# A change to a kernel

A Trainium2 kernel in Tile. Each change is traced through the code before it is run; then its result is given, and at the end why.

## The inputs

From the reference program:

~~~python
D_MODEL = 1024
BATCH = 1
SEQ = 1024
DEPTH = 1
GRID_W = 64
CTX_LEN = 256
N_FOURIER_GROUPS = 4
FOURIER_GROUP_DIM = 128
FOURIER_WIDTH = N_FOURIER_GROUPS * FOURIER_GROUP_DIM
DN_HEADS = 8
DN_HEAD_DIM = 128
DN_WIDTH = DN_HEADS * DN_HEAD_DIM
DN_CONV = 3
DN_CHUNK = 64
N_DIR = 2
N_BRANCH = 2
D_FF = 2816
FFN_CONV = 3
NORM_EPS = 1e-6
L2_EPS = 1e-6
OFF_F = 0
OFF_Q = OFF_F + FOURIER_WIDTH
OFF_K = OFF_Q + DN_WIDTH
OFF_V = OFF_K + DN_WIDTH
OFF_Z = OFF_V + DN_WIDTH
OFF_B = OFF_Z + DN_WIDTH
OFF_A = OFF_B + N_DIR * DN_HEADS
OFF_G = OFF_A + N_DIR * DN_HEADS
IN_WIDTH = OFF_G + N_BRANCH * D_MODEL
kernel_name = "hybrid_fourier_deltanet_convffn_dit"
_drawn_inputs = setup_inputs
def setup_inputs(seed: int = 0) -> dict:
    key = jax.random.key(seed)
    ks = jax.random.split(key, 24)
    nrm = lambda k, shape, scale: jax.random.normal(k, shape, jnp.float32) * scale
    gain = lambda k, n: 1.0 + nrm(k, (DEPTH, n), 0.02)
    x = nrm(ks[0], (BATCH, SEQ, D_MODEL), 1.0)
    c = nrm(ks[1], (BATCH, D_MODEL), 1.0)
    ctx = nrm(ks[2], (BATCH, CTX_LEN, D_MODEL), 1.0)
    c_ctx = nrm(ks[3], (D_MODEL,), 1.0)
    w_ada = nrm(ks[4], (DEPTH, D_MODEL, 6 * D_MODEL), 0.5 * D_MODEL ** -0.5)
    b_ada = nrm(ks[5], (DEPTH, 6 * D_MODEL), 0.01)
    norm_pre_mix = gain(ks[6], D_MODEL)
    norm_post_mix = gain(ks[7], D_MODEL)
    norm_pre_ffn = gain(ks[8], D_MODEL)
    norm_post_ffn = gain(ks[9], D_MODEL)
    w_in = nrm(ks[10], (DEPTH, D_MODEL, IN_WIDTH), D_MODEL ** -0.5)
    conv_qkv = nrm(ks[11], (DEPTH, DN_CONV, 3 * DN_WIDTH), DN_CONV ** -0.5)
    a_log = jnp.log(jax.random.uniform(ks[12], (DEPTH, N_DIR, DN_HEADS), jnp.float32, 1.0, 16.0))
    dt = jnp.exp(jax.random.uniform(ks[13], (DEPTH, N_DIR, DN_HEADS), jnp.float32,
                                    math.log(1e-3), math.log(1e-1)))
    dt_bias = dt + jnp.log(-jnp.expm1(-dt))
    dn_norm = gain(ks[14], DN_HEAD_DIM)
    w_fourier = nrm(ks[15], (DEPTH, FOURIER_WIDTH, D_MODEL), FOURIER_WIDTH ** -0.5)
    w_dn = nrm(ks[16], (DEPTH, DN_WIDTH, D_MODEL), DN_WIDTH ** -0.5)
    w_out = nrm(ks[17], (DEPTH, D_MODEL, D_MODEL), D_MODEL ** -0.5)
    w_up = nrm(ks[18], (DEPTH, D_MODEL, 2 * D_FF), D_MODEL ** -0.5)
    conv_ffn = nrm(ks[19], (DEPTH, FFN_CONV, FFN_CONV, D_FF), 1.0 / FFN_CONV)
    w_down = nrm(ks[20], (DEPTH, D_FF, D_MODEL), D_FF ** -0.5)
    return {"x": x, "c": c, "ctx": ctx, "c_ctx": c_ctx, "w_ada": w_ada, "b_ada": b_ada,
            "norm_pre_mix": norm_pre_mix, "norm_post_mix": norm_post_mix,
            "norm_pre_ffn": norm_pre_ffn, "norm_post_ffn": norm_post_ffn,
            "w_in": w_in, "conv_qkv": conv_qkv, "a_log": a_log, "dt_bias": dt_bias,
            "dn_norm": dn_norm, "w_fourier": w_fourier, "w_dn": w_dn, "w_out": w_out,
            "w_up": w_up, "conv_ffn": conv_ffn, "w_down": w_down}
def setup_inputs(seed=0):
    import zlib
    import numpy as np
    out = dict(_drawn_inputs(seed))
    spreads = {}
    factors = {'ctx': 7.279,
     'c_ctx': 8.0,
     'b_ada': 3.65,
     'norm_pre_mix': 6.765,
     'norm_post_mix': 8.0,
     'norm_pre_ffn': 23.582,
     'norm_post_ffn': 32.267,
     'dn_norm': 8.0}
    for name, (base, spread) in spreads.items():
        noise = np.random.default_rng([zlib.crc32(name.encode()), seed]).standard_normal(out[name].shape)
        drawn = base * np.exp(spread * noise) if base else spread * noise
        out[name] = __import__('jax').numpy.asarray(drawn.astype(out[name].dtype))
    for name, factor in factors.items():
        out[name] = (out[name] * factor).astype(out[name].dtype)
    return out
~~~

## The kernel

This version passes the check below. Parts that the changes do not touch are left out, as marked.

~~~python
import heapq
import math
import numpy as np
import concourse.bass as bass
import concourse.tile as tile
from concourse import mybir
F32 = mybir.dt.float32
F32R = mybir.dt.float32r
AF = mybir.ActivationFunctionType
ALU = mybir.AluOpType
PSUM = bass.MemoryType.PSUM
DRAM = bass.MemoryType.DRAM
P = 128
T = 1024
TC = 256
D = 1024
KT = D // P
NH = 8
NF = 4
DFF = 2816
NC_FF = DFF // P
EPS = 1e-6
# ... lines 23 to 28 stand in the diff
    out, cur = [], None
    for tok in side.replace("(", " ( ").replace(")", " ) ").split():
        if tok == "(":
            cur = []
        elif tok == ")":
            out.append(cur)
            cur = None
        elif cur is None:
            out.append([tok])
        else:
            cur.append(tok)
    return out
def _rearranged(arr, pattern, sizes):
    lhs, rhs = (_groups(p_) for p_ in pattern.split("->"))
    dims, names = [], []
    for g, n in zip(lhs, arr.shape):
        known = math.prod(sizes[x] for x in g if x in sizes)
        for x in g:
            dims.append(sizes[x] if x in sizes else n // known if len(g) > 1 else n)
            names.append(x)
    arr = arr.reshape(dims).transpose([names.index(x) for g in rhs for x in g])
    flat, i = [], 0
    for g in rhs:
        flat.append(math.prod(arr.shape[i:i + len(g)]))
# ... lines 53 to 83 stand in the diff
        self.slot, self.arr, self.dtype, self.chain, self.region = slot, arr, dtype, chain, region
    @property
    def shape(self):
        return self.arr.shape
# ... lines 88 to 94 stand in the diff
        new, shared = _rearranged(self.arr, pattern, sizes)
        return self._next(new, ("rearrange", (pattern,), sizes), None if shared else self.arr)
    def broadcast_to(self, shape):
        return self._next(np.broadcast_to(self.arr, shape), ("broadcast_to", (list(shape),), {}))
    def bitcast(self, dtype):
        return self._next(self.arr, ("bitcast", (dtype,), {}), dtype=dtype)
    def resolve(self):
        ap = self.slot.get()
        for name, args, kw in self.chain:
# ... lines 104 to 122 stand in the diff
        self.prog, self.name, self.real = prog, name, real
# ... lines 124 to 130 stand in the diff
    try:
        return np.shares_memory(a, b, max_work=2000)
    except Exception:
        return True
class Program:
    LAT = {("PE", "DVE"): 200, ("PE", "ACT"): 200, ("DVE", "PE"): 256, ("ACT", "PE"): 281}
    def __init__(self, tc):
# ... lines 138 to 150 stand in the diff
        n = math.prod(shape[1:])
        ins = [x for x in list(args[1:]) + list(kw.values()) if isinstance(x, View)]
        psum = any(v.slot.space == PSUM for v in ins)
        if eng == "PE":
            if method == "transpose":
                return args[1].shape[0] * 2 / 2.4
            rhs = args[2]
            n = max(math.prod(rhs.shape[1:]), math.prod(args[1].shape[1:]))
            return n * (1 if rhs.dtype == F32R and n >= 256 else 4) / 2.4 + 2
        if eng == "DVE":
            if method == "reciprocal":
                return 65 + 6.3 * n
            ptr = any(v.shape[-1] == 1 and v.arr.size <= P for v in ins) and method in ("tensor_scalar", "scalar_tensor_tensor")
            fast = method in ("tensor_copy", "tensor_scalar") and not psum and out.slot.space != PSUM
            return 66 + n / (1.92 if fast else 0.96) + (61 if ptr else 0)
        if eng == "ACT":
            aps = any(isinstance(kw.get(x), View) for x in ("scale", "bias", "accum_out"))
            return (51 if psum else 93) + n * 0.833 + (93 if aps else 0)
        if eng == "POOL":
            if method == "memset":
                return 36 + 0.83 * n
            if kw.get("op") == ALU.pow:
                return 300 + 165 * n
            if method == "tensor_copy":
                return 119 + 3.33 * n
            if method == "affine_select":
                return 1060
            return 140 + 2.12 * n
        run = 1
        view = out if isinstance(out, View) else args[1]
        if isinstance(view, View):
            a_ = view.arr
            for d in range(a_.ndim - 1, -1, -1):
                if a_.shape[d] > 1 and a_.strides[d] != run:
                    break
                run *= a_.shape[d]
# ... lines 187 to 255 stand in the diff
        todo, order = [o for o in nodes if not left[o]], []
        while todo:
            o = todo.pop()
            order.append(o)
            for q in o.succs:
                left[q] -= 1
                if not left[q]:
                    todo.append(q)
# ... lines 264 to 293 stand in the diff
                if can[n]:
                    t = free[n]
                elif wait[n]:
                    t = max(free[n], wait[n][0][0])
                else:
                    continue
                if best is None or t < best[0]:
                    best = (t, n)
            t, n = best
            while wait[n] and wait[n][0][0] <= t + AHEAD:
                _, c, o = heapq.heappop(wait[n])
                heapq.heappush(can[n], (-o.rank, c, o))
            o = heapq.heappop(can[n])[2]
            t = max(t, o.ready)
            o.start = t
# ... lines 309 to 340 stand in the diff
        if o.eng == q.eng and o.eng != "SP":
            return 0.0 if o.eng == "PE" else 127.0
# ... lines 343 to 367 stand in the diff
    wst = pool("wst", bufs=3)
    def cload(name, shape=None, src=None):
        src = a[name] if src is None else src
        t = const.tile(list(shape or src.shape), F32, name=f"c_{name}")
        sp.dma_start(t, src)
        return t
    def ps(tag, shape, name):
        return psum.tile(shape, F32, tag=tag, name=name, bufs=2 if tag == "pp" else 1)
    rota = [["pp"], 0]
    def bank(shape, name):
        rota[1] += 1
        return ps(rota[0][rota[1] % len(rota[0])], shape, name)
    cc = cload("cc")
    ident = cload("ident", src=a["cst"][:, 0:128])
# ... lines 382 to 387 left out
    ve.tensor_scalar(convw, convw, 0.5, None, op0=ALU.mult)
    def split_half(src, h, l, name, eng=None):
        w = wst.tile([P, HALF], F32, tag="w", name=f"w_{name}", bufs=2)
        sp.dma_start(w, src)
        split(h, l, w, se, eng)
    def weights(src, name, eng=None):
        parts = []
        for o in range(0, src.shape[-1], HALF):
            h = wst.tile([P, HALF], F32R, tag="h", name=f"h_{name}{o}")
            l = wst.tile([P, HALF], F32R, tag="l", name=f"l_{name}{o}")
            split_half(src[:, o:o + HALF], h, l, f"{name}{o}", eng)
            parts.append((h, l))
# ... lines 400 to 404 left out
    def product(pt, wl, rhs, nk=KT):
# ... lines 406 to 418 left out
        (eng_l or ve).tensor_tensor(l, src, h.bitcast(F32), op=ALU.subtract)
# ... lines 420 to 422 left out
    dp = pool("delta", bufs=1, side="right")
    bufs = {"qT": 2, "kT": 3, "F": 2, "LT": 4, "th": 2,
            "N": 4, "qh": 2, "S": 4, "R": 2, "vt": 3}
    dp.sizes = {None: T, "th": HALF, "CL": HALF, "K1": HALF, "K2": HALF, "BT": HALF, "tmp": 256,
                "S": P, "R": P, "vt": P}
    def dt(tag, name, shape=(P, T), dtype=F32):
        return dp.tile(list(shape), dtype, tag=tag, name=name, bufs=bufs.get(tag, 1))
    s = const.tile([P, KT, 2], F32, name="silu_c")
    th = dt("vt", "tanh_c", (P, KT, 2))
    se.activation(th, cc, AF.Tanh, scale=0.5)
    ve.tensor_scalar(s, cc, 0.5, None, op0=ALU.mult)
    ve.scalar_tensor_tensor(s, th, 1.0, s, op0=ALU.add, op1=ALU.mult)
    def rms(xt, name, junk):
        ss = const.tile([P, 1], F32, tag="ss", name=f"ss_{name}", bufs=4)
        se.activation(junk, xt, AF.Square, accum_out=ss)
        ve.tensor_scalar(ss, ss, 1.0 / D, EPS, op0=ALU.mult, op1=ALU.add)
        po.tensor_tensor(ss, ss, mhalf[:, 0:1], op=ALU.pow)
        return ss
    def normed(src, name, tags):
        xs = []
        for i, tag in enumerate(tags):
            xt = dt(tag, f"{name}{i}")
            sp.dma_start(xt, src[i * P:(i + 1) * P, :])
            ss = rms(xt, f"{name}{i}", dt("kn", f"junk_{name}{i}"))
            ve.tensor_scalar(xt, xt, ss, None, op0=ALU.mult)
            xs.append(xt)
        return xs
    def transposed(xn, k, name, tag):
        pt = ps(tag, [P, HALF], f"tr_{name}{k}")
        for i, x_ in enumerate(xn):
            te.transpose(pt[:, i * P:(i + 1) * P], x_[:, k * P:(k + 1) * P], ident)
        return pt
    XY = ("X0", "X1", "Y0", "Y1")
    hcp = pool("hc", bufs=1, side="right")
    hcH = [hcp.tile([P, 4, TC], F32R, name=f"hcH{i}") for i in range(2)]
    hcL = [hcp.tile([P, 4, TC], F32R, name=f"hcL{i}") for i in range(2)]
    xc = [dt(("vn", "GR")[i], f"xc{i}", (P, 4, TC)) for i in range(2)]
    cs = normed(a["ctx"], "ctx", ["LT", "LT"])
    for k in range(KT):
        ve.tensor_copy(xc[k // 4][:, k % 4, :], transposed(cs, k, "c", XY[k % 4])[:, 0:TC])
# ... lines 463 to 480 stand in the diff
        split(hcH[k // 4][:, k % 4, :], hcL[k // 4][:, k % 4, :], xt)
    def hidden_x():
        for g in range(2):
            hs = slice(g * HALF, (g + 1) * HALF)
            xs = normed(a["x"][hs, :], f"x{g}", (["LT"] * 4, ["F", "F", "qh", "qh"])[g])
            for k in range(KT):
                pt = transposed(xs, k, f"x{g}", XY[k % 4])
                xt = dt("th", f"xm{k}{g}", (P, HALF))
                se.activation(xt, pt, AF.Identity, scale=mod[:, 8 + k, 0:1], bias=mod[:, k, 0:1])
                split(hH[k][:, hs], hL[k][:, hs], xt, ve, (ve, po)[k % 2])
# ... lines 491 to 499 left out
    def decays():
        ba = dt("CL", "ba", (P, NCH, 32))
        wba = weights(a["wi"][0], "ba")
        rows = dt("qT", "barows", (32, T))
        rowc = dt("K2", "barowc", (32, TC))
        pt = ps("pp", [P, HALF], "ba_c")
        product(pt[:, 0:TC], wba, hc)
        ve.tensor_copy(rowc, pt[0:32, 0:TC])
        for g in range(2):
            pt = ps("pp", [P, HALF], f"ba_x{g}")
            product(pt, wba, hxh(g))
            ve.tensor_copy(rows[:, g * HALF:(g + 1) * HALF], pt[0:32, :])
        bat = ps("pd", [P, NCH, 32], "bat")
        for c in range(NCH):
            src = rows[:, c * P:(c + 1) * P] if c < 8 else rowc[:, (c - 8) * P:(c - 7) * P]
# ... lines 515 to 527 left out
        ve.tensor_scalar(e_, e_, 1.0, None, op0=ALU.add)
# ... lines 529 to 534 left out
        ve.scalar_tensor_tensor(y, y, 0.0, e_, op0=ALU.max, op1=ALU.add)
        ve.scalar_tensor_tensor(gl_, y, -1.0, alog.rearrange("p (o i) -> p o i", o=1).broadcast_to([P, NCH, 16]),
                                op0=ALU.mult, op1=ALU.mult)
        gps = ps("pd", [P, 4, 80], "gps")
# ... lines 539 to 556 left out
        gtp = ps("pd", [80, 2, P], "gtp")
# ... lines 558 to 595 left out
        ve.tensor_scalar(rk, squares(src, name, ("pd", "pd")), EPS, None, op0=ALU.add)
# ... lines 597 to 600 left out
        ve.tensor_scalar(qn, squares(src, name, ("pd", "pd")), P * EPS, P * EPS * EPS, op0=ALU.mult, op1=ALU.add)
# ... lines 602 to 607 left out
        ve.tensor_tensor(bk, cols(beta), rkb, op=ALU.mult)
        ve.tensor_tensor(b2, bk, rkb, op=ALU.mult)
# ... lines 610 to 631 left out
            pt = ps("pd", [P, 4, P], f"kk_{name}{g}")
# ... lines 633 to 648 left out
                pt = ps("pd", [P, 4, P], f"qkp_{name}{g}")
# ... lines 650 to 681 left out
    def merge_blocks(name, LTs, bk, k2):
# ... lines 683 to 686 left out
        for t_ in (nf, nb):
# ... lines 688 to 693 left out
        pa = ps("pm", [P, NU, 32], f"pa_{name}")
        for u in range(NU):
            for q in range(2):
                lo, hi = bnd[2 * q], bnd[2 * q + 1]
# ... lines 698 to 707 left out
        pb = ps("pm", [P, NU, 32], f"pb_{name}")
        for u in range(NU):
            for q in range(2):
                lo, hi = bnd[2 * q], bnd[2 * q + 1]
                te.matmul(pb[lo, u, :], f1[lo, u, :], am[lo, u, :], start=True, stop=True)
                te.matmul(pb[hi, u, :], b2_[hi, u, :], am[hi, u, :], start=True, stop=True)
        for q in range(2):
            lo, hi = bnd[2 * q], bnd[2 * q + 1]
            se.activation(nf[lo, :, hi], pb[lo], AF.Copy)
            ve.tensor_copy(nb[hi, :, lo], pb[hi])
        pc = ps("pm", [P, NU, 32], f"pc_{name}")
# ... lines 719 to 723 left out
        pd_ = ps("pm", [P, NU, 64], f"pdd_{name}")
# ... lines 725 to 729 left out
        pe_ = ps("pm", [P, NU, 64], f"pee_{name}")
# ... lines 731 to 751 left out
            pt = ps("pp", [P, HALF], f"pc{which}_{h}")
# ... lines 753 to 766 left out
    def step(name, d, S, kT, kn, vn, N, c1, egl_, etl_, qh=None, QKT=None, oo=None, add=False, last=False):
# ... lines 768 to 797 left out
    def prepare_ctx(p, kT, rk, qT, qn):
        made = {}
# ... lines 800 to 814 left out
    def scan_ctx(p, kT, rk, qT, qn, vT, co, cols, fl, N):
        kn, vn = tokens(kT, vT, f"c{p}")
        c1, eglc, etlc = co[3], cols(egl), cols(etl)
        for hh in range(4):
            S = [None, None]
# ... lines 820 to 867 left out
    def scan_head(h, kT, rk, qT, qn, vT, co, cols, fl, N):
# ... lines 869 to 877 left out
        S = []
        for d in range(2):
            s0 = dt_s(f"S0_{h}{d}")
# ... lines 881 to 896 left out
        pt = ps("Y1", [8, P], f"rst{h}")
# ... lines 898 to 903 left out
    def side(kind, n):
# ... lines 905 to 907 left out
        def keep(g, hs, pt):
# ... lines 909 to 911 left out
            t_ = dt("th", f"{kind}h{n}{g}", (P, HALF))
# ... lines 913 to 915 left out
            else:
                se.activation(t_, pt, AF.Tanh, scale=0.5)
                sp.dma_start(gd[int(kind[1]), n, :, hs], t_)
        proj_rows(wl, hxh, f"{kind}_{n}", keep)
    stages = [(f"c{p}", kq_ctx, v_ctx, prepare_ctx, scan_ctx, p) for p in range(2)]
    stages += [(f"x{h}", kq_head, v_head, prepare_head, scan_head, h) for h in range(NH)]
    made, vals, prep, blocks, merged = {}, {}, {}, {}, {}
# ... lines 923 to 928 left out
    def project_kq(i):
        made[i] = stages[i][1](stages[i][5])
# ... lines 931 to 934 left out
    def ready_up(i):
        prep[i] = stages[i][3](stages[i][5], *made[i])
# ... lines 937 to 940 left out
    def merge(i):
        co, _, fl = prep[i]
        merged[i] = merge_blocks(stages[i][0], fl[1], co[2], blocks.pop(i))
    rest = [("z", h) for h in range(NH)] + [(f"g{e}", k) for k in range(KT) for e in (1, 0)]
    def sides(n):
        for _ in range(min(n, len(rest))):
            side(*rest.pop(0))
    project_kq(0)
    hidden_x()
    decays()
# ... lines 951 to 962 stand in the diff
    for i, (name, _, _, _, scan, n) in enumerate(stages):
        ready_up(i + 1)
        co, cols, fl = prep.pop(i)
        scan(n, *made.pop(i), vals.pop(i), co, cols, fl, merged.pop(i))
# ... lines 967 to 972 left out
        if i >= 8:
            side("f", 2 * i - 16)
            side("f", 2 * i - 15)
    ffd = dram.tile([NF, P, T], F32, name="ffd")
    cosn = [dt("F", f"cos{i}", (P, 2, HALF)) for i in range(2)]
# ... lines 978 to 989 left out
    for g4 in range(NF):
# ... lines 991 to 994 left out
        rev = ft[:, T - 1:HALF:-1]
# ... lines 996 to 1000 left out
        for e in range(2):
            pt = ps(("pd", "pm")[e], [P, 4, P], f"dft{g4}{e}")
            for i in range(4):
                te.matmul(pt[:, i, :], fold[:, e, i * P:(i + 1) * P], (cd, sd)[e], start=True, stop=True)
            se.activation(gh[:, e], pt, AF.Copy)
        pt = ps("pd", [1, P], f"mid{g4}")
        te.matmul(pt, ft[:, HALF:HALF + 1], cd, start=True, stop=True)
        mid = dt("R", f"mid{g4}", (1, P))
        ve.tensor_copy(mid, pt)
        pb_ = ps("pd", [P, HALF], f"dfb{g4}")
        for i in range(4):
            te.matmul(pb_, gh[:, 1, i, :], sinn[i // 2][:, i % 2, :], start=i == 0, stop=i == 3)
        bs = dt("K1", f"bs{g4}", (P, HALF))
        se.activation(bs, pb_, AF.Copy)
        pa_ = ps("pm", [P, HALF], f"dfa{g4}")
        for i in range(4):
            te.matmul(pa_, gh[:, 0, i, :], cosn[i // 2][:, i % 2, :], start=i == 0, stop=False)
        te.matmul(pa_, mid, alt, start=False, stop=True)
        fo = dt("GR", f"fo{g4}")
        ve.tensor_tensor(fo[:, 0:HALF], pa_, bs, op=ALU.subtract)
        ve.tensor_tensor(fo[:, T - 1:HALF:-1], pa_[:, 1:HALF], bs[:, 1:HALF], op=ALU.add)
        sp.dma_start(ffd[g4, :, 0:HALF], fo[:, 0:HALF])
        sp.dma_start(ffd[g4, :, HALF + 1:T], fo[:, HALF + 1:T])
# ... lines 1024 to 1031 stand in the diff
    mp = pool("mH", bufs=17, side="right")
    def m_tile(p_, name, dtype=F32R):
        return p_.tile([P, HALF], dtype, tag="m", name=name)
    def half_rows(tiles):
        return lambda g: (lambda k: (tiles[k][0][:, g * HALF:(g + 1) * HALF], tiles[k][1][:, g * HALF:(g + 1) * HALF]))
    ozp = pool("oz", bufs=1, side="right")
    oz = [(ozp.tile([P, T], F32R, name=f"ozH{h}"), ozp.tile([P, T], F32R, name=f"ozL{h}")) for h in range(NH)]
    zt = pool("zt", bufs=2, side="right")
    dn = const.tile([P, 1], F32, name="dnw")
    sp.dma_start(dn, a["dn"])
    def gated(h, g):
        hs = slice(g * HALF, (g + 1) * HALF)
        rb, ot, hz, tz = (zt.tile([P, HALF], F32, tag=t_, name=f"{t_}{h}{g}") for t_ in ("rb", "ot", "hz", "tz"))
# ... lines 1045 to 1047 left out
        ve.tensor_tensor(ot, ot, rb, op=ALU.mult)
        se.activation(tz, hz, AF.Tanh)
        ve.scalar_tensor_tensor(hz, tz, 1.0, hz, op0=ALU.add, op1=ALU.mult)
        ve.scalar_tensor_tensor(hz, hz, dn, ot, op0=ALU.mult, op1=ALU.mult)
        split(oz[h][0][:, hs], oz[h][1][:, hs], hz, se, po)
    def gate_product(kind, n):
        e = int(kind[1])
        wl = weights(a["wi"][(37, 45)[e] + n], f"g{e}_{n}")
        def keepg(g, hs, pt):
            t_ = zt.tile([P, HALF], F32, tag="gs", name=f"gs{e}{n}{g}")
            se.activation(t_, pt, AF.Tanh, scale=0.5)
            sp.dma_start(gd[e, n, :, hs], t_)
        proj_rows(wl, hxh, f"g{e}_{n}", keepg)
    for h in range(NH):
        for _ in range(-(-len(rest) // (NH - h))):
            gate_product(*rest.pop(0))
# ... lines 1064 to 1072 left out
        for lo, hi in ((0, HALF), (HALF + 1, T)):
# ... lines 1074 to 1093 left out
            pt = ps("pd", [1, HALF], f"ada2_{i}{g}")
# ... lines 1095 to 1102 left out
                pq = ps("pd", [P, 4], f"ada2t_{i}{g}")
# ... lines 1104 to 1112 left out
    for k in range(KT):
        wl = weights(a["wd"][k], f"d{k}")
        def used(g, hs, pt):
# ... lines 1116 to 1128 left out
    for k in range(KT):
        wl = weights(a["wf"][k], f"wf{k}")
        def usef(g, hs, pt):
            t_ = gt.tile([P, HALF], F32, tag="t", name=f"tf{k}{g}")
# ... lines 1133 to 1141 left out
        h_, l_ = wop.tile([P, D], F32R, name=f"woH{k}"), wop.tile([P, D], F32R, name=f"woL{k}")
        fill(h_, l_, a["wo"][k * P:(k + 1) * P, :], f"wo{k}")
        wo.append((h_, l_))
    close(gt)
    close(fp)
    x1d = dram.tile([T, D], F32, name="x1d")
    wp = pool("wp", bufs=2, side="right")
    g1r = wp.tile([P, D], F32, name="g1r", bufs=1)
    sp.dma_start(g1r, grow[0:1, :].broadcast_to([P, D]))
    h2H, h2L = [[None] * 2 for _ in range(KT)], [[None] * 2 for _ in range(KT)]
    def post(y2, res, grow_, name, pl, tags=("jk", "pt"), nb=2):
        sq = const.tile([P, 2], F32, tag="sq", name=f"sq_{name}", bufs=4)
        for g in range(2):
            se.activation(pl.tile([P, HALF], F32, tag=tags[0], name=f"jk_{name}{g}", bufs=nb), y2[g], AF.Square,
                          accum_out=sq[:, g:g + 1])
        ve.tensor_tensor(sq[:, 0:1], sq[:, 0:1], sq[:, 1:2], op=ALU.add)
        ve.tensor_scalar(sq[:, 0:1], sq[:, 0:1], 1.0 / D, EPS, op0=ALU.mult, op1=ALU.add)
        po.tensor_tensor(sq[:, 1:2], sq[:, 0:1], mhalf[:, 0:1], op=ALU.pow)
        for g in range(2):
            hs = slice(g * HALF, (g + 1) * HALF)
            t_ = pl.tile([P, HALF], F32, tag=tags[1], name=f"pt_{name}{g}", bufs=nb)
            ve.scalar_tensor_tensor(t_, y2[g], sq[:, 1:2], grow_[:, hs], op0=ALU.mult, op1=ALU.mult)
            ve.tensor_tensor(res[:, hs], res[:, hs], t_, op=ALU.add)
    xn = []
    for t in range(8):
        xt = wp.tile([P, D], F32, tag="xt", name=f"xr{t}", bufs=6)
        sp.dma_start(xt, a["x"][t * P:(t + 1) * P, :])
        pts = [bank([P, HALF], f"wo{t}{g}") for g in range(2)]
        n = 0
        for k in range(KT):
            ts_ = slice((t % 4) * P, (t % 4 + 1) * P)
            for m_, w_ in ((mH[k][t // 4], wo[k][0]), (mH[k][t // 4], wo[k][1]), (mL[k][t // 4], wo[k][0])):
                for g in range(2):
                    te.matmul(pts[g], m_[:, ts_], w_[:, g * HALF:(g + 1) * HALF], start=n == 0, stop=n == 23)
# ... lines 1176 to 1183 stand in the diff
        if t % 4 == 3:
            g = t // 4
            def dst(k):
                h2H[k][g] = m_tile(mp, f"h2H{k}{g}")
                h2L[k][g] = m_tile(lp, f"h2L{k}{g}")
                return h2H[k][g], h2L[k][g]
            for k in range(KT):
                pt = transposed(xn[-4:], k, f"h2{g}", ("pd", "pm")[k % 2])
                hh = wp.tile([P, HALF], F32, tag="hh", name=f"hh{k}{g}")
                se.activation(hh, pt, AF.Identity, scale=mod2[:, 8 + k:9 + k], bias=mod2[:, k:k + 1])
# ... lines 1194 to 1201 stand in the diff
    fpl = pool("ffn", bufs=2, side="right")
    cf = fpl.tile([P, NC_FF, 9], F32, name="cf", bufs=1)
    sp.dma_start(cf, a["cf"])
    ve.tensor_scalar(cf, cf, 0.5, None, op0=ALU.mult)
    apad = [fpl.tile([P, GR + 2, GW + 2], F32, name=f"apad{i}", bufs=1) for i in range(2)]
    for t_ in apad:
        po.memset(t_, 0.0)
    def h2(g):
        return lambda k: (h2H[k][g], h2L[k][g])
    def up_a(c):
# ... lines 1212 to 1216 left out
        acc = fpl.tile([P, GR, GW], F32, tag="acc", name=f"acc{c}")
# ... lines 1218 to 1224 left out
        th_ = fpl.tile([P, T], F32, tag="th", name=f"th{c}", bufs=1)
        se.activation(th_, acc, AF.Tanh)
        ve.scalar_tensor_tensor(acc, th_, 1.0, acc, op0=ALU.add, op1=ALU.mult)
        return acc
    def up_u(c, acc):
        wl = weights(a["wu"][NC_FF + c], f"uu{c}")
        gH = fpl.tile([P, T], F32R, tag="gH", name=f"gH{c}", bufs=4)
        gL = fpl.tile([P, T], F32R, tag="gL", name=f"gL{c}", bufs=4)
# ... lines 1233 to 1238 left out
    def down(first, gs, i0):
        ws = []
        for i in range(len(gs)):
            h_, l_ = dwp.tile([P, D], F32R, tag="h", name=f"wdH{i0 + i}"), dwp.tile([P, D], F32R, tag="l", name=f"wdL{i0 + i}")
            fill(h_, l_, a["wn"][(i0 + i) * P:(i0 + i + 1) * P, :], f"wn{i0 + i}")
            ws.append((h_, l_))
        for t in range(8):
            pts = [ps(f"{'XY'[g]}{t % 2}", [P, HALF], f"dn{i0}_{t}{g}") for g in range(2)]
            n, last = 0, 3 * len(gs) - 1
            ts_ = slice(t * P, (t + 1) * P)
            for i in range(len(gs)):
                for m_, w_ in ((gs[i][0], ws[i][0]), (gs[i][0], ws[i][1]), (gs[i][1], ws[i][0])):
                    for g in range(2):
                        te.matmul(pts[g], m_[:, ts_], w_[:, g * HALF:(g + 1) * HALF], start=n == 0, stop=n == last)
                    n += 1
            for g in range(2):
                hs = slice(g * HALF, (g + 1) * HALF)
                if first:
                    se.activation(y2[t][:, hs], pts[g], AF.Copy)
                else:
                    ve.tensor_tensor(y2[t][:, hs], y2[t][:, hs], pts[g], op=ALU.add)
    rota[0] = ["pp"]
    accs, gs, gi, i0 = {}, [], 0, 0
    for c in range(NC_FF + 1):
        if c < NC_FF:
            accs[c] = up_a(c)
        if c >= 1:
            gs.append(up_u(c - 1, accs.pop(c - 1)))
            if len(gs) == groups[gi]:
                down(gi == 0, gs, i0)
                i0 += len(gs)
                gs, gi = [], gi + 1
    g2r = fpl.tile([P, D], F32, tag="th", name="g2r", bufs=1)
    sp.dma_start(g2r, grow[1:2, :].broadcast_to([P, D]))
# ... lines 1273 to 1279 stand in the diff
    ident = np.eye(P)
    upper = (j[:, None] <= j[None, :]).astype(np.float64)
    lower = (j[:, None] >= j[None, :]).astype(np.float64)
    ang = 2 * np.pi * ((j[:, None] * j[None, :]) % P) / P
    sc = 1.0 / math.sqrt(T * P)
    cst = np.concatenate([ident, upper, lower, np.cos(ang) * sc, np.sin(ang) * sc], 1)
    t = np.arange(HALF)
    an = 2 * np.pi * ((t[:, None] * t[None, :]) % T) / T
# ... lines 1288 to 1291 left out
def _layout(i):
# ... lines 1293 to 1296 left out
    col = lambda v: np.ascontiguousarray(v.reshape(-1, P).T)
    w_in = f("w_in")[0]
    order = [w_in[:, 4608:4736]]
    for h in range(NH):
        for base in (1536, 2560, 512):
            order.append(w_in[:, base + h * P:base + (h + 1) * P])
    order += [w_in[:, 0:512], w_in[:, 3584:4608], w_in[:, 4640:6688]]
    arr = {
        "x": f("x")[0], "ctx": f("ctx")[0],
        "cc": np.ascontiguousarray(np.stack([f("c")[0].reshape(KT, P).T, f("c_ctx").reshape(KT, P).T], -1)),
# ... lines 1307 to 1312 left out
        "dn": f("dn_norm")[0].reshape(P, 1),
        "wf": ctile(f("w_fourier")[0]), "wd": ctile(f("w_dn")[0]), "wo": f("w_out")[0],
        "wu": ctile(f("w_up")[0]), "wn": f("w_down")[0],
        "cf": np.ascontiguousarray(f("conv_ffn")[0].reshape(9, NC_FF, P).transpose(2, 1, 0)),
# ... lines 1317 to 1331 stand in the diff
    arrays = _layout(inputs)
    nc = _build(arrays)
    r = _run(nc, [{f"in_{k}_dram": v for k, v in arrays.items()}], core_ids=[0])
    return r.results[0]["out_0_dram"].reshape(1, T, D)
~~~

## The check

Each version is built for the chip and then run in the instruction-level simulator with its race detector on. The run must end, and the outputs must be finite and agree with the reference within bounds. A version can fail by a data race, a semaphore race, a deadlock, NaN or inf, wrong values, a read of memory that it has not written, or a refusal by the build. The simulator fills memory that was never written with NaN and refuses most reads of bytes that still belong to an earlier tile. Tile gives a tile its slot at its first write; tiles of one tag take their slots in the order in which the code first writes them, while other ready work may be reordered; a deadlock over slots is found when the kernel is built. The race detector takes semaphore waits and drains, with what follows from them, as order. Queue order serves between TensorE's matmuls and transposes, except in the row-tile case below; on another engine it does not order a compute instruction's write after an earlier compute instruction's read, whatever the distance. It also counts as data races, when nothing orders them, two engines on one PSUM bank and 32-partition quadrant, reads included; two matmuls from different row tiles of one tiling mode into one bank and quadrant; and two Pool instructions in which different Q7 cores both read or both write the same 16 partitions, the cores being counted from each operand's start partition. A wait on an engine's compute instruction covers its earlier compute instructions. Most reads of SBUF or PSUM bytes last written under another tensor's name are refused, padding included.

## Change 1, to the kernel above

~~~diff
--- before.py
+++ after.py
@@ -23,6 +23,7 @@
 SIDES = (2, 2, 1, 1, 1, 1, 1, 1, 1, 1)
 AHEAD = 50
 HALF = 512
+WORDS = 53200
 GW = 64
 GR = T // GW
 def _groups(side):
@@ -53,31 +54,18 @@
         i += len(g)
     new = arr.reshape(flat)
     return new, np.may_share_memory(new, arr)
+class Region:
+    def __init__(self, size):
+        self.size, self.addr, self.tile = size, None, None
 class Slot:
-    def __init__(self, pool, key, bufs, args, kw, shape):
-        self.pool, self.key, self.bufs, self.args, self.kw = pool, key, bufs, args, kw
+    def __init__(self, prog, space, region, shape, dtype, name):
+        self.prog, self.space, self.region, self.shape, self.dtype, self.name = prog, space, region, shape, dtype, name
         self.arr = np.empty(shape, np.int8)
-        self.tile, self.reads, self.writes, self.ops, self.gate = None, [], [], [], None
+        self.tile, self.reads, self.writes, self.first = None, [], [], []
+        self.used = []
     def get(self):
         if self.tile is None:
-            shape, dtype = self.args
-            fixed = self.prog.fixed.get(self.key)
-            if fixed is None:
-                self.tile = self.pool.tile(shape, dtype, **self.kw)
-            else:
-                i = self.turn % len(fixed)
-                if not isinstance(fixed[i], tuple):
-                    fixed[i] = (fixed[i](), dtype)
-                t = fixed[i]
-                assert t[1] == dtype
-                if self.space == DRAM:
-                    self.tile = t[0]
-                else:
-                    self.tile = t[0][0:shape[0], 0:math.prod(shape[1:])]
-                    if len(shape) > 2:
-                        names = "abcd"[:len(shape) - 1]
-                        self.tile = self.tile.rearrange(f"p ({' '.join(names)}) -> p {' '.join(names)}",
-                                                        **dict(zip(names, shape[1:])))
+            self.tile = self.prog.place(self)
         return self.tile
 class View:
     def __init__(self, slot, arr, dtype, chain=(), region=None):
@@ -88,7 +76,8 @@
     def span(self):
         return self.arr if self.region is None else self.region
     def _next(self, arr, step, region=None, dtype=None):
-        return View(self.slot, arr, dtype or self.dtype, self.chain + (step,), self.region if self.region is not None else region)
+        return View(self.slot, arr, dtype or self.dtype, self.chain + (step,),
+                    self.region if self.region is not None else region)
     def __getitem__(self, i):
         return self._next(self.arr[i], ("__getitem__", (i,), {}))
     def rearrange(self, pattern, **sizes):
@@ -104,19 +93,26 @@
             ap = getattr(ap, name)(*args, **kw)
         return ap
 class Pool:
-    def __init__(self, prog, pool, name, bufs, space):
-        self.prog, self.pool, self.name, self.bufs, self.space = prog, pool, name, bufs, space
-        self.sizes = {None: HALF} if space == PSUM else {}
+    def __init__(self, prog, name, bufs, space, side):
+        self.prog, self.name, self.bufs, self.space, self.side = prog, name, bufs, space, side
+        self.sizes, self.tags, self.turn, self.owned = {}, {}, {}, []
+    def region(self, size):
+        r = Region(size)
+        self.owned.append(r)
+        return r
     def tile(self, shape, dtype, tag=None, name=None, bufs=None):
-        n = bufs or self.bufs
-        kw = {"name": name}
-        if tag is not None:
-            kw["tag"] = tag
-        if bufs is not None:
-            kw["bufs"] = bufs
-        slot = Slot(self.pool, None if tag is None else (self.name, tag), n, (list(shape), dtype), kw, tuple(shape))
-        slot.prog, slot.space, slot.size = self.prog, self.space, self.sizes.get(tag, self.sizes.get(None))
-        self.prog.made(slot)
+        size = math.prod(shape[1:])
+        if tag is None:
+            region = self.region(size)
+        else:
+            if tag not in self.tags:
+                self.tags[tag] = [self.region(self.sizes.get(tag, size)) for _ in range(bufs or self.bufs)]
+            i = self.turn.get(tag, 0)
+            self.turn[tag] = i + 1
+            region = self.tags[tag][i % len(self.tags[tag])]
+            region.size = max(region.size, size)
+        slot = Slot(self.prog, self.space, region, tuple(shape), dtype, name)
+        self.prog.slots.append(slot)
         return View(slot, slot.arr, dtype)
 class Engine:
     def __init__(self, prog, name, real):
@@ -124,7 +120,10 @@
     def __getattr__(self, method):
         return lambda *args, **kw: self.prog.record(self, method, args, kw)
 class Op:
-    __slots__ = ("eng", "method", "args", "kw", "cost", "preds", "succs", "n", "ready", "rank", "start", "slot", "done")
+    __slots__ = ("eng", "method", "args", "kw", "cost", "preds", "succs", "n", "ready", "rank", "start")
+    def __init__(self, eng=None, method=None, args=(), kw=None, n=-1, cost=0.0):
+        self.eng, self.method, self.args, self.kw, self.n, self.cost = eng, method, args, kw, n, cost
+        self.preds, self.succs, self.ready, self.start = {}, [], 0.0, None
 def _meet(a, b):
     if not np.may_share_memory(a, b):
         return False
@@ -138,13 +137,48 @@
         self.tc, nc = tc, tc.nc
         self.eng = {n: Engine(self, n, e) for n, e in (("PE", nc.tensor), ("DVE", nc.vector), ("ACT", nc.scalar),
                                                        ("POOL", nc.gpsimd), ("SP", nc.sync))}
-        self.ops, self.tags, self.turns, self.fixed, self.recording = [], {}, {}, {}, False
-    def made(self, slot):
-        if slot.key is not None:
-            slot.turn = self.turns.get(slot.key, 0)
-            self.turns[slot.key] = slot.turn + 1
-            if self.recording:
-                self.tags.setdefault(slot.key, []).append(slot)
+        self.ops, self.slots, self.events, self.live = [], [], [], []
+    def pool(self, name, bufs=1, space=None, side="left"):
+        p = Pool(self, name, bufs, space, side)
+        if space is None:
+            self.events.append((True, p))
+        return p
+    def close(self, p):
+        self.events.append((False, p))
+    def lay_out(self):
+        stacks = {"left": [], "right": []}
+        self.words = top = 0
+        for opened, p in self.events:
+            mine = stacks[p.side]
+            if not opened:
+                assert mine.pop() is p
+                continue
+            at = sum(r.size for q in mine for r in q.owned)
+            mine.append(p)
+            for r in p.owned:
+                r.addr = at if p.side == "left" else WORDS - at - r.size
+                at += r.size
+            used = sum(r.size for st in stacks.values() for q in st for r in q.owned)
+            assert used <= WORDS, (p.name, used, [(q.name, sum(r.size for r in q.owned)) for st in stacks.values() for q in st])
+    def place(self, slot):
+        r, shape = slot.region, slot.shape
+        if slot.space == DRAM:
+            if r.tile is None:
+                r.tile = self.real[DRAM].tile(list(shape), slot.dtype, name=slot.name)
+            return r.tile
+        if slot.space == PSUM:
+            if r.tile is None:
+                r.tile = self.real[PSUM].tile([P, HALF], F32, name=slot.name)
+            t, at = r.tile, 0
+        else:
+            t, at = self.arena, r.addr
+        t = t[0:shape[0], at:at + math.prod(shape[1:])]
+        if slot.dtype != F32:
+            t = t.bitcast(slot.dtype)
+        if len(shape) > 2:
+            names = "abcd"[:len(shape) - 1]
+            t = t.rearrange(f"p ({' '.join(names)}) -> p {' '.join(names)}", **dict(zip(names, shape[1:])))
+        return t
     def cost(self, eng, method, args, kw):
         out = args[0] if args else kw["out"]
         shape = out.shape
@@ -187,69 +221,64 @@
         total = math.prod(shape) * 4
         return max(60.0, total / 359.0 * (1 if run * 4 >= 512 else 2))
     def record(self, engine, method, args, kw):
-        if not self.recording:
-            return self.issue(engine, method, args, kw)
-        op = Op()
-        op.eng, op.method, op.args, op.kw = engine.name, method, args, kw
-        op.preds, op.succs, op.n, op.done = {}, [], len(self.ops), False
-        op.cost = self.cost(engine.name, method, args, kw)
+        op = Op(engine.name, method, args, kw, len(self.ops), self.cost(engine.name, method, args, kw))
         out = args[0] if args else kw["out"]
-        outs = [v for v in (out, kw.get("accum_out")) if isinstance(v, View)]
-        ins = [v for k_, v in list(enumerate(args[1:])) + list(kw.items())
-               if isinstance(v, View) and k_ not in ("out", "accum_out")]
-        for v in ins:
-            self.access(op, v, False)
-        for v in outs:
-            self.access(op, v, True)
+        for k_, v in list(enumerate(args[1:])) + list(kw.items()):
+            if isinstance(v, View) and k_ not in ("out", "accum_out"):
+                self.access(op, v, False)
+        for v in (out, kw.get("accum_out")):
+            if isinstance(v, View):
+                self.access(op, v, True)
         self.ops.append(op)
     def access(self, op, view, write):
         slot = view.slot
         span = slot.arr if slot.space == PSUM else view.span()
         hit = False
-        if slot.space != DRAM or not write:
-            for o, a_ in slot.writes:
-                if o is not op and _meet(a_, span):
-                    op.preds[o] = True
-                    hit = True
+        for o, a_ in slot.writes if slot.space != DRAM or not write else ():
+            if o is not op and _meet(a_, span):
+                op.preds[o] = hit = True
+        for o, a_ in slot.reads if write else ():
+            if o is not op and _meet(a_, span):
+                op.preds[o] = hit = True
         if write:
-            for o, a_ in slot.reads:
-                if o is not op and _meet(a_, span):
-                    op.preds[o] = True
-                    hit = True
             if span.size == slot.arr.size and slot.space != DRAM:
                 slot.writes, slot.reads = [], []
             slot.writes.append((op, span))
         else:
             slot.reads.append((op, span))
-        if not hit and not any(o is op for o, _ in slot.ops):
-            slot.ops.append((op, True))
-        else:
-            slot.ops.append((op, False))
+        if not hit:
+            slot.first.append(op)
+        slot.used.append(op)
+    def gates(self):
+        nodes, live, last = [], [], {}
+        for slot in self.slots:
+            if not slot.used:
+                continue
+            g, r = Op(), slot.region
+            if slot.space is None:
+                lo, hi = r.addr, r.addr + r.size
+                old = [e for e in live if e[0] < hi and lo < e[1]]
+                live = [e for e in live if not (lo <= e[0] and e[1] <= hi)]
+                live.append((lo, hi, slot, g))
+            else:
+                old = [last[r]] if r in last else []
+                last[r] = (0, 0, slot, g)
+            for _, _, s_, g_ in old:
+                g.preds[g_] = True
+                for o in s_.used:
+                    g.preds[o] = True
+            for o in slot.first:
+                if o not in g.preds:
+                    o.preds[g] = True
+            nodes.append(g)
+        return nodes
     def issue(self, engine, method, args, kw):
         real = lambda v: v.resolve() if isinstance(v, View) else v
         return getattr(engine.real, method)(*[real(v) for v in args], **{k_: real(v) for k_, v in kw.items()})
-    def flush(self):
-        ops, nodes = self.ops, []
-        for slots in self.tags.values():
-            gate = None
-            for i, slot in enumerate(slots):
-                if not slot.ops:
-                    continue
-                g = Op()
-                g.eng, g.cost, g.preds, g.succs, g.n, g.done = None, 0.0, {}, [], -1, False
-                if gate is not None:
-                    g.preds[gate] = True
-                if i >= slot.bufs:
-                    for o, _ in slots[i - slot.bufs].ops:
-                        g.preds[o] = True
-                for o, first in slot.ops:
-                    if first:
-                        o.preds[g] = True
-                gate = g
-                nodes.append(g)
-        nodes += ops
+    def schedule(self):
+        ops = self.ops
+        nodes = self.gates() + ops
         for o in nodes:
-            o.preds = {p_: True for p_ in o.preds if not p_.done}
             for p_ in o.preds:
                 p_.succs.append(o)
         left = {o: len(o.preds) for o in nodes}
@@ -264,30 +293,27 @@
         assert len(order) == len(nodes), "the recorded order cannot be met"
         for o in reversed(order):
             o.rank = o.cost + max((q.rank + self.lat(o, q) for q in o.succs), default=0.0)
-            o.ready = 0.0
         left = {o: len(o.preds) for o in nodes}
         free = {n: 0.0 for n in self.eng}
         wait, can = {n: [] for n in self.eng}, {n: [] for n in self.eng}
-        count, dma = 0, 0.0
+        count, dma, hw = 0, 0.0, 0.0
         issued = []
-        def release(o):
-            nonlocal count
-            work = [o]
-            while work:
-                o_ = work.pop()
-                if o_.eng is None:
-                    for q in o_.succs:
-                        settle(q, o_.ready, o_, work)
-                else:
-                    count += 1
-                    heapq.heappush(wait[o_.eng], (o_.ready, count, o_))
-        def settle(q, t, o, work):
+        def settle(q, t, work):
             q.ready = max(q.ready, t)
             left[q] -= 1
             if not left[q]:
                 work.append(q)
-        for o in [o for o in nodes if not left[o]]:
-            release(o)
+        def release(work):
+            nonlocal count
+            while work:
+                o = work.pop()
+                if o.eng is None:
+                    for q in o.succs:
+                        settle(q, o.ready, work)
+                else:
+                    count += 1
+                    heapq.heappush(wait[o.eng], (o.ready, count, o))
+        release([o for o in nodes if not left[o]])
         for _ in range(len(ops)):
             best = None
             for n in self.eng:
@@ -309,32 +335,29 @@
             issued.append(o)
             if n == "SP":
                 free[n] = t + 60
-                dma = max(dma, t + 1200) + o.cost
+                hw = max(hw, t + 50) + 460
+                dma = max(dma, hw + 700) + o.cost
                 end = dma
             else:
                 free[n] = end = t + o.cost
             work = []
             for q in o.succs:
-                settle(q, end + self.lat(o, q), o, work)
-            for q in work:
-                release(q)
+                settle(q, end + self.lat(o, q), work)
+            release(work)
         self.span = max(free.values())
-        for key, slots in self.tags.items():
-            if key not in self.fixed:
-                s0 = slots[0]
-                shape = s0.args[0] if s0.space == DRAM else [P, s0.size or max(math.prod(s_.args[0][1:]) for s_ in slots)]
-                make = lambda i, s0=s0, shape=shape, key=key: lambda: s0.pool.tile(
-                    shape, s0.args[1], name=f"{key[0]}_{key[1]}_{i}", bufs=1)
-                self.fixed[key] = [make(i) for i in range(s0.bufs)]
+        return issued
+    def run(self):
+        self.lay_out()
+        issued = self.schedule()
+        pools = [self.tc.alloc_tile_pool(name=n, bufs=1, **kw) for n, kw in
+                 (("arena", {}), ("banks", {"space": PSUM}), ("spill", {"space": DRAM}))]
+        self.real = {PSUM: pools[1], DRAM: pools[2]}
+        self.arena = pools[0].tile([P, WORDS], F32, name="arena")
         with self.tc.manual_schedule():
             for o in issued:
                 self.issue(self.eng[o.eng], o.method, o.args, o.kw)
-        for o in ops:
-            o.done = True
-        for slots in self.tags.values():
-            for s_ in slots:
-                s_.ops = []
-        self.ops = []
+        for p in pools[::-1]:
+            p.release()
     def lat(self, o, q):
         if q.eng is None or o.eng is None:
             return 0.0
@@ -343,25 +366,13 @@
         if o.eng == "SP":
             return 1900.0 if q.eng != "SP" else 900.0
         return self.LAT.get((o.eng, q.eng), 200.0)
-def body(tc, a, out, upto=99, dbg=None):
-    live, prog = [], Program(tc)
-    def pool(name, **kw):
-        p = tc.alloc_tile_pool(name=name, **kw)
-        live.append(p)
-        return Pool(prog, p, name, kw.get("bufs", 1), kw.get("space"))
-    def close(p):
-        live.remove(p.pool)
-        p.pool.release()
-    layer(prog, a, out, pool, close, upto, dbg)
-    for p in live[::-1]:
-        p.release()
-def layer(prog, a, out, pool, close, upto, dbg):
+def body(tc, a, out):
+    prog = Program(tc)
+    layer(prog, a, out)
+    prog.run()
+def layer(prog, a, out):
     te, ve, se, po, sp = (prog.eng[n] for n in ("PE", "DVE", "ACT", "POOL", "SP"))
-    prog.recording = True
-    dbg = dbg or {}
-    def dump(name, ap):
-        if name in dbg:
-            sp.dma_start(dbg[name], ap)
+    pool, close = prog.pool, prog.close
     const = pool("const", bufs=1)
     dram = pool("dram", bufs=1, space=DRAM)
     psum = pool("psum", bufs=2, space=PSUM)
@@ -463,18 +474,22 @@
     mod = const.tile([P, 16, 2], F32, name="mod")
     bada = const.tile([P, 16], F32, name="bada")
     sp.dma_start(bada, a["bada"])
-    pm_ = ps("pm", [P, 16, 2], "modp")
+    rows = [ps(t_, [2, HALF], f"modr_{t_}") for t_ in ("pd", "pm", "pp", "pp")]
     for k in range(KT):
         for half in range(2):
             w = dt("N", f"wada{k}_{half}")
             sp.dma_start(w, a["w_ada"][k * P:(k + 1) * P, half * 1024:(half + 1) * 1024])
-            for j in range(8):
-                te.matmul(pm_[:, half * 8 + j, :], w[:, j * P:(j + 1) * P], s[:, k, :],
-                          start=k + half + j == 0, stop=k == KT - 1 and half * 8 + j == 15)
+            for j in range(2):
+                te.matmul(rows[half * 2 + j], s[:, k, :], w[:, j * HALF:(j + 1) * HALF], start=k == 0, stop=k == KT - 1)
+    pm_ = ps("pm", [P, 16, 2], "modp")
+    for q in range(4):
+        mr = dt("th", f"modrow{q}", (2, HALF))
+        ve.tensor_copy(mr, rows[q])
+        for j in range(4):
+            te.transpose(pm_[:, q * 4 + j, :], mr[:, j * P:(j + 1) * P], ident[0:2, 0:2])
     ve.tensor_tensor(mod, pm_, bada.rearrange("p (i o) -> p i o", o=1).broadcast_to([P, 16, 2]), op=ALU.add)
     for c in range(2):
         ve.scalar_tensor_tensor(mod[:, 8:16, c], mod[:, 8:16, c], 1.0, gpre[:, 0:8], op0=ALU.add, op1=ALU.mult)
-    dump("mod", mod)
     for k in range(KT):
         xt = xc[k // 4][:, k % 4, :]
         se.activation(xt, xt, AF.Identity, scale=mod[:, 8 + k, 1:2], bias=mod[:, k, 1:2])
@@ -951,12 +966,9 @@
     project_v(0)
     project_kq(1)
     project_v(1)
-    prog.flush()
     close(hcp)
     dp2 = pool("delta2", bufs=1, side="right")
-    for i in range(4):
-        prog.fixed[("delta", "F")].append(lambda i=i: dp2.pool.tile([P, T], F32, name=f"F2_{i}"))
-    bufs["F"] = 6
+    dp.tags["F"] += [dp2.region(T) for _ in range(4)]
     ready_up(0)
     invert(0)
     merge(0)
@@ -1024,8 +1036,6 @@
     pt = ps("pd", [P, NF], "dftn")
     te.matmul(pt, cd, asum, start=True, stop=True)
     ve.tensor_copy(fcol, pt)
-    prog.flush()
-    prog.recording = False
     close(dp2)
     close(dp)
     rota[0] = ["pp", "pp", "X0", "X1", "Y0", "Y1"]
@@ -1176,8 +1186,6 @@
                 n += 1
         post(pts, xt, g1r, f"o{t}", wp)
         sp.dma_start(x1d[t * P:(t + 1) * P, :], xt)
-        if "x1" in dbg:
-            sp.dma_start(dbg["x1"][t * P:(t + 1) * P, :], xt)
         ss = rms(xt, f"n2_{t}", wp.tile([P, D], F32, tag="junk", name=f"junk2_{t}", bufs=1))
         ve.tensor_scalar(xt, xt, ss, None, op0=ALU.mult)
         xn.append(xt)
@@ -1194,8 +1202,6 @@
                 split(*dst(k), hh, ve, po)
     close(wp)
     close(wop)
-    if upto < 6:
-        return
     yp = pool("y2", bufs=1)
     y2 = [yp.tile([P, D], F32, name=f"y2_{t}") for t in range(8)]
     dwp = pool("wd", bufs=3)
@@ -1273,7 +1279,7 @@
     for t in range(8):
         xt = fpl.tile([P, D], F32, tag="acc", name=f"xo{t}")
         sp.dma_start(xt, x1d[t * P:(t + 1) * P, :])
-        post([y2[t][:, 0:HALF], y2[t][:, HALF:D]], xt, g2r, f"f{t}", fpl, ("gH", "gL"), 4)
+        post([y2[t][:, 0:HALF], y2[t][:, HALF:D]], xt, g2r, f"f{t}", fpl, ("jk", "pt"), 1)
         sp.dma_start(out[t * P:(t + 1) * P, :], xt)
 def _consts():
     j = np.arange(P)
@@ -1317,15 +1323,14 @@
     }
     arr.update(_consts())
     return {k: np.ascontiguousarray(v) for k, v in arr.items()}
-def _build(arrays, upto=99, dbg=None):
+def _build(arrays):
     import concourse.bacc as _bacc
     nc = _bacc.Bacc("TRN2", target_bir_lowering=False, num_devices=1)
     args = {k: nc.dram_tensor(f"in_{k}_dram", v.shape, mybir.dt.from_np(v.dtype), kind="ExternalInput").ap()
             for k, v in arrays.items()}
     o = nc.dram_tensor("out_0_dram", (T, D), F32, kind="ExternalOutput").ap()
-    dd = {k: nc.dram_tensor(f"dbg_{k}", s, F32, kind="ExternalOutput").ap() for k, s in (dbg or {}).items()}
     with tile.TileContext(nc) as tc:
-        body(tc, args, o, upto, dd)
+        body(tc, args, o)
     return nc
 def kernel(**inputs):
     from concourse.bass_utils import run_bass_kernel_spmd as _run
~~~

### Trace

1. The diff, hunk by hunk.
- `WORDS = 53200`: width of one SBUF arena tile.
- `Region`, `Slot`, `View._next`, `Pool.tile`: a tile becomes a turn in a fixed ring of regions per tag.
- `Op.__init__`, `pool`, `close`, `lay_out`, `place`: left and right stacks inside the arena; one `[P, HALF]` PSUM tile per PSUM region; one DRAM tile per DRAM region.
- `record`, `access`, `gates`, `schedule`, `run`: the whole kernel is recorded and scheduled once; one gate node per slot orders reuse.
- `body`, `layer`, `_build`: debug paths go.
- Modulation: four `rows` tiles in tags "pd", "pm", "pp", "pp"; `pm_` ("pm") is filled by transposes from `mr` ("th").
- Both `prog.flush()` calls go; tag "F" gains four regions of `dp2`.
- The last `post` uses new `fpl` tags "jk" and "pt", one buffer each.

2. How many regions does tag "pm" have? `ps` passes `bufs=2 if tag == "pp" else 1`, and `Pool.tile` builds `range(bufs or self.bufs)` regions. So "pm" has one region, "pd" one, "pp" two. The turn index is `i % len(self.tags[tag])`, which is always 0 for "pm". The total is pp 2, pd 1, pm 1, X0, X1, Y0, Y1: 8 tiles of `[P, HALF]` fp32, 2 KiB per partition each. The Trainium skill, "PSUM — Partial Sum Buffer", gives 8 banks of 2 KiB per partition, so the count fits exactly.

3. Which slots share that region? The list `for t_ in ("pd", "pm", "pp", "pp")` gives `rows[0]` the pd region, `rows[1]` the pm region, `rows[2]` pp turn 0 and `rows[3]` pp turn 1. Then `pm_ = ps("pm", [P, 16, 2], "modp")` takes pm turn 1, and 1 % 1 = 0. `rows[1]` and `pm_` therefore hold the same `Region`, and `rows[1]` stands earlier in `self.slots`.

4. Accesses of `rows[1]`. With `half * 2 + j` = 1 (half 0, j 1) it is written by eight matmuls, k = 0 to 7, `start` at k = 0 and `stop` at k = 7. It is read once, by `ve.tensor_copy(mr, rows[q])` at q = 1; call this C1. `slot.used.append(op)` runs on every access, so `rows[1].used` holds the eight matmuls and C1.

5. Accesses of `pm_`, by trip. For PSUM `span = slot.arr`, the whole slot.
- q = 0: C0 copies `rows[0]` into mr0. Transposes T0 to T3 write `pm_[:, 0..3, :]`. T0 finds no earlier write or read, so it enters `pm_.first`. T1 to T3 each depend on the one before.
- q = 1: C1 copies `rows[1]` into mr1; T4 to T7 read mr1 and follow T3.
- q = 3: T12 to T15, then the add into `mod` reads `pm_`.

In written order T0 writes partitions 0 to 127, columns 0:2 of the bank, before C1 reads partitions 0:2, columns 0:512 of it. Does the gate hold T0 back? In `gates`, for the slot `pm_`, `old = [last[r]]` is the entry of `rows[1]`. The loop `for o in s_.used: g.preds[o] = True` puts C1 among the gate's predecessors. T0 is not among them, so `o.preds[g] = True` makes T0 wait for the gate. T0 is thus issued after C1.

6. Does that edge close a cycle? C1 depends on the last matmul into `rows[1]` and on the gate of mr1. Tag "th" has `bufs["th"] = 2`. The printed earlier use of the name `th` is `dt("vt", "tanh_c", ...)`, another tag, so mr0 to mr3 take turns 0 to 3 and regions 0, 1, 0, 1. The gate of mr1 has no earlier slot in region 1. Unlike the removed `flush`, `gates` does not chain one turn of a tag to the previous turn; it links only slots that overlap. C1 therefore does not depend on T0. C2 waits for T0 to T3 (region 0), and C3 waits for T4 to T7. The order C0, C1, T0–T3, C2, T4–T7, C3, T8–T15 is feasible, and the assertion on the recorded order holds here. Both slots resolve to one real tile `r.tile`, so Tile sees C1's read followed by T0's write and adds the wait.

7. Values and legality of the new modulation. `rows[q]` is `s[:, k, :].T @ w`, shape [2, 512], columns q·512 onward of `w_ada`. The four groups accumulate in four different banks, so no `start` clears another group's bits. Transpose j of trip q takes [2, 128] to [128, 2] at index q·4 + j, covering columns (q·4 + j)·128, the same as the old `half * 8 + j`. The identity `ident[0:2, 0:2]` matches the two input partitions. The transposes land on stale rows data; each has to overwrite. The call passes no flag, as in `transposed`, where four transposes fill one reused bank; the builder's flag is not printed. All 32 columns are written before the add.

8. Float32r operands through the arena. The arena is declared once: `pools[0].tile([P, WORDS], F32, name="arena")`. `place` then gives an F32R slot as `t.bitcast(slot.dtype)`. Before, such a tile was declared F32R itself. The writers in `split` write through the F32R view and the matmuls read it, so view dtypes agree. But one tensor now has fp32 writers (the DMAs into `w`, `xt`) and float32r matmul readers, including on the same bytes after region reuse: `hcp`'s F32R regions are reused by `dp2`. Whether the build tests float32r producers per tensor or per access, the Trainium skill does not say. This stays open.

9. Space. 53200 × 4 = 212,800 bytes. The Trainium skill, "SBUF — State Buffer", gives 224 KiB less 16 KiB of scratch: 229,376 − 16,384 = 212,992 bytes. The margin is under 200 bytes, and 212,800 is a multiple of 32. On these numbers the arena fits. The inner check `assert used <= WORDS` counts every region a pool ever owns. `fpl` grows by 2 × 512 words = 4 KiB for "jk" and "pt", live through the whole FFN phase. The totals cannot be formed because pool lines are left out. The change keeps no slack visible, and growth of 1024 words is a real risk to that assertion.

10. Region reuse in SBUF. A new slot's gate takes every overlapping `live` entry with all its users. An entry leaves `live` only when covered wholly, and its gate is chained through `g.preds[g_]`. Slots are listed in creation order, so a slot made early and used late matters. `F` after `close(hcp)`: the four `dp2` regions overlay `hcH`/`hcL` (4 × 1024 words). Their gates wait for all `hc` readers, `project_kq(1)` and `project_v(1)` being recorded before. The ring length changes from 2 to 6 at that point; earlier slots keep their regions, since `region` is fixed at creation.

11. Removed barriers. After the second `flush`, instructions were handed to Tile in written order; now they are reordered on recorded edges. DRAM: a read depends on overlapping `slot.writes`; `x1d[t*P:(t+1)*P]` is read back over the same rows. Accesses with two outputs are covered by `accum_out`. Partial first writes, such as `apad` interiors, follow the memset by overlap. In `post`, the "jk" ring orders writes through gates. All SBUF is now one tensor, so the refusal of reads under another tensor's name cannot fire; ordering rests on Tile's overlap tracking inside that tensor, which already served sub-views of the fixed tiles. The lines of the scan and merge are left out.

12. Weighing. The sharing of the "pm" bank is closed by `g.preds[o] = True` and by the two "th" regions. No printed line yields a certain race, cycle or wrong value. The open items are build-side: the margin of under 200 bytes, the `lay_out` assertion and float32r views of an fp32 tensor. None is shown to fail by printed lines. The riskiest new access is T0's write into the bank of `rows[1]`, closed in `gates`. The forecast is a pass, with a build refusal as the likeliest alternative.

Verdict before the run: it passes the check (chance of passing: 57 in 100).

### Result

The version deadlocked.

~~~text
DeadlockException: Deadlock detected!
Tile modr_pp_109 (needed by I-110, InstMatmult from kernel.py::277) is waiting for a slot of tag 'modr_pp' (without tag= or offset=, a tile's tag is its name) of pool 'banks' (bufs=1); all of that tag's slots are held by modr_pp_106.
If the tiles on a line above must be live at the same time, raise bufs= for their tag or give some of them another tag.
  line 1338, in kernel: nc = _build(arrays)
  line 1332, in _build: with tile.TileContext(nc) as tc:
~~~

## Trying a fix

`modr_pp_109` waits for the only slot of tag `modr_pp` in `banks`, held by `modr_pp_106`. The list `("pd", "pm", "pp", "pp")` gives its last two entries one name, `modr_pp`, but two `Region` objects, turns 0 and 1 of `pp`. `place` makes one real tile per region with `name=slot.name` and no tag, so both tiles fall under one tag of a pool opened with `bufs=1`. The first tile holds that slot until its last access, and through `r.tile` it also serves every later slot of its region; the second can never get a slot. `place` set this off; the repeated f-string supplied the collision. A repair must give every region's tile its own name. Renaming `rows` would mend this pair; the DRAM branch also takes its name from the slot, so here the name is given to the region.

~~~diff
--- before.py
+++ after.py
@@ -99,4 +99,5 @@
     def region(self, size):
         r = Region(size)
+        r.name = f"{self.name}_{len(self.owned)}"
         self.owned.append(r)
         return r
@@ -165,9 +166,9 @@
         if slot.space == DRAM:
             if r.tile is None:
-                r.tile = self.real[DRAM].tile(list(shape), slot.dtype, name=slot.name)
+                r.tile = self.real[DRAM].tile(list(shape), slot.dtype, name=r.name)
             return r.tile
         if slot.space == PSUM:
             if r.tile is None:
-                r.tile = self.real[PSUM].tile([P, HALF], F32, name=slot.name)
+                r.tile = self.real[PSUM].tile([P, HALF], F32, name=r.name)
             t, at = r.tile, 0
         else:
~~~

The index `len(self.owned)` differs for every region of a pool, so the eight PSUM tiles get eight tags of one slot each, which fits eight banks; DRAM tiles are separated likewise. No size or order changes. `lay_out` and `schedule` finished before this message, so their assertions held. What the deadlock may still hide is a refusal of float32r views in the arena, or a race or wrong value after reordering. Those weigh less than the closed fault. Chance of passing: 80 in 100.

The patched version was refused by the build.

~~~text
DOES NOT COMPILE: [INTERNAL_ERROR] [NCC_INLA001] Unhandled exception with message: === BIR verification failed ===
Reason: Instruction output is consumed by FP32r matmult I-276 but is not rounded to FP32r
Instruction: I-67
Opcode: DMACopy
Instruction Source: (DMACopy: I-67)Source Kernel "_build:"File "kernel.py",line 278
Output index: 0
Argument AP:
Access Pattern: [[53200,128],[1,1024]]
Offset: 44624
Memory Location: {arena_63}@SB<0,16512>(128x212800)#Internal DebugInfo: <arena_63||[128, 53200]>
[cut]
~~~

### A second try, on top of the first

The first fault is gone: the tiles of `banks` no longer deadlock, and the build reaches its verifier, which shows a second fault. DMA copy I-67 writes 1024 words at offset 44624 of `arena_63`, and the output counts as consumed by FP32r matmult I-276 without rounding to FP32r; the message is cut after that. Step 8 of the trace left this open. `run` declares one F32 arena, and `place` gives every F32R slot a `bitcast` view of it, so raw DMA writes and float32r operands share one memory location. Likely the verifier matches them by location. The repair has to give each SBUF slot a tile of its own dtype while regions still share bytes: a tile placed at its region's address. Two separate arenas would forfeit the sharing. Sizes are rounded to 32 bytes, so that padding meets no neighbour.

~~~diff
--- before.py
+++ after.py
@@ -103,5 +103,5 @@
         return r
     def tile(self, shape, dtype, tag=None, name=None, bufs=None):
-        size = math.prod(shape[1:])
+        size = -(-math.prod(shape[1:]) // 8) * 8
         if tag is None:
             region = self.region(size)
@@ -173,8 +173,6 @@
             t, at = r.tile, 0
         else:
-            t, at = self.arena, r.addr
+            t, at = self.arena.tile([P, math.prod(shape[1:])], slot.dtype, name=slot.name, offset=r.addr * 4), 0
         t = t[0:shape[0], at:at + math.prod(shape[1:])]
-        if slot.dtype != F32:
-            t = t.bitcast(slot.dtype)
         if len(shape) > 2:
             names = "abcd"[:len(shape) - 1]
@@ -354,5 +352,5 @@
                  (("arena", {}), ("banks", {"space": PSUM}), ("spill", {"space": DRAM}))]
         self.real = {PSUM: pools[1], DRAM: pools[2]}
-        self.arena = pools[0].tile([P, WORDS], F32, name="arena")
+        self.arena = pools[0]
         with self.tc.manual_schedule():
             for o in issued:
~~~

Each slot becomes its own tensor, so a DMA into an F32 slot is no longer a producer of an F32R operand. Tile makes a placed tile's first write wait for the last use of earlier tiles on its bytes, and `gates` already issues in that order. The risks are that `offset=` counts something other than bytes, that rounding small tiles up to 8 words breaks `used <= WORDS`, and hidden races or partly written reads. Chance of passing: 55 in 100.

The patched version passed the check.

The run confirms the two repairs together; the patched version was not run on a chip. It cures both faults, with one region name per PSUM or DRAM tile and one placed tile per SBUF slot, and gives up the single arena tensor. The 8-word rounding was not tested alone, nor was the DRAM rename. "A repair must give every region's tile its own name" is too strong: a distinct `tag=` per region would also separate the slots.

## Why change 1 failed

The deciding rule for the first fault is in its message: without `tag=` or `offset=`, a tile's tag is its name. Two real tiles of one name in a pool with `bufs=1` therefore share one slot, and the first tile also serves the later slots of its region, which come after `mod` and so after the second tile's matmuls, so the wait holds in every order. The earlier kernel was protected by unique names, `f"{key[0]}_{key[1]}_{i}"`. Eight PSUM tiles were legal by the count of banks all along.

The second rule comes from the build's verifier, as its message puts it for this DMA copy from a kernel input: an output that an FP32r matmult consumes has to be rounded to FP32r by the instruction that writes it. A raw DMA copy does not round. With one F32 arena under every slot, DMA writes and float32r operands stood in one memory location. The earlier kernel made its tiles with their own dtype, and `assert t[1] == dtype` kept a fixed tile to one dtype. In the patched version the F32 tiles of `dp2` still take bytes of the F32R tiles `hcH` and `hcL`, under names of their own, and the build accepts it.

On a chip. The build stops while the instructions are being ordered, so no program exists and nothing reaches a chip.

The trace in hindsight. Step 2 counted "8 tiles of `[P, HALF]` fp32" and closed with "the count fits exactly". It assumed that each region gets its own real slot. Step 3 placed "`rows[2]` pp turn 0 and `rows[3]` pp turn 1" but never evaluated their names. No step followed `name=slot.name` in `place` into `alloc_tile_pool(name=n, bufs=1, **kw)`, or listed the unique naming among the removed lines. Writing out the four names gives four tiles under three tags. Step 7's "The four groups accumulate in four different banks" is false for the same reason. Step 12's "No printed line yields a certain race, cycle or wrong value" leaves out a deadlock that the printed lines make certain, and its forecast of a pass is false.

Step 8 named the second fault's lines, DMA writers and float32r readers on one fp32 tensor, and left them open; the first try's run shows the build refusing them.

Steps 4 to 6 on the "pm" region stand, and step 9's 212,800 bytes recounts. Both assertions that the trace weighed held, and `used <= WORDS` held again in the patched version, whose small regions are rounded up to 8 words.

To carry over. When a change creates untagged Tile tiles whose names come from a format string, write out every name per pool and compare the number of same-named tiles that are live together with the `bufs` of their tag. Check also whether the removed code was what kept the names unique. When tiles of several dtypes are merged into views of one tensor, check that no DMA copy from a kernel input writes without rounding to float32r into a tensor that float32r matmuls read.
